# A change to a kernel

A Trainium2 kernel in Tile. Each change is traced through the code before it is run; then its result is given, and at the end why.

## The inputs

From the reference program:

~~~python
D_MODEL = 1024
BATCH = 1
SEQ = 256
DEPTH = 2
HEAD_DIM = 64
N_HEADS = D_MODEL // HEAD_DIM
SB_HEADS = N_HEADS // 2
NSA_HEADS = N_HEADS - SB_HEADS
NSA_KV_GROUPS = 2
FOX_HEADS = N_HEADS
CMP_LEN = 32
CMP_STRIDE = 16
SEL_LEN = 64
SEL_TOP = 16
WINDOW = 512
N_BRANCH = 3
Q_BLOCK = 128
ROPE_THETA = 500000.0
ROT_DIM = HEAD_DIM // 4
D_FF = 256 * ((8 * D_MODEL // 3 + 255) // 256)
CONV_WIDTH = 3
NORM_EPS = 1e-6
N_EVEN = (DEPTH + 1) // 2
N_ODD = DEPTH // 2
SB_W = SB_HEADS * HEAD_DIM
NSA_QW = NSA_HEADS * HEAD_DIM
NSA_KVW = NSA_KV_GROUPS * HEAD_DIM
EVEN_SPLITS = (SB_W, SB_W, SB_W, NSA_QW) + (NSA_KVW,) * 6 + (NSA_HEADS * N_BRANCH,)
EVEN_IN = sum(EVEN_SPLITS)
FOX_W = FOX_HEADS * HEAD_DIM
ODD_SPLITS = (FOX_W, FOX_W, FOX_W, FOX_HEADS)
ODD_IN = sum(ODD_SPLITS)
N_A_LAYERS = DEPTH // 2
N_B_LAYERS = DEPTH - N_A_LAYERS
D_FF_2 = 2816
A_HEADS = 8
A_KEY_DIM = 128
A_VAL_DIM = D_MODEL // A_HEADS
A_FORGET_DIM = A_HEADS * A_KEY_DIM
A_CHUNK = 64
B_GROUPS = 3
def setup_inputs(seed=0):
    out = dict(first_inputs(seed))
    for name, value in second_inputs(seed + 1).items():
        if name != "x":
            out[name + "_2"] = value
    return out
def setup_inputs(seed=0):
    import zlib
    import numpy as np
    out = dict(_drawn_inputs(seed))
    spreads = {}
    factors = {'ev_cmp_pos_k': 8.0, 'ffn_conv_b': 3.286, 'k_gain_2': 4.075, 'b_q_gain_2': 3.897}
    for name, (base, spread) in spreads.items():
        noise = np.random.default_rng([zlib.crc32(name.encode()), seed]).standard_normal(out[name].shape)
        drawn = base * np.exp(spread * noise) if base else spread * noise
        out[name] = jnp.asarray(drawn.astype(out[name].dtype))
    for name, factor in factors.items():
        out[name] = (out[name] * factor).astype(out[name].dtype)
    return out
~~~

## The kernel

This version passes the check below. Parts that the changes do not touch are left out, as marked.

~~~python
import math
from contextlib import ExitStack
import numpy as np
import concourse.bass as bass
import concourse.tile as tile
from concourse import mybir
from concourse._compat import with_exitstack
F32 = mybir.dt.float32
F32R = mybir.dt.float32r
BF16 = mybir.dt.bfloat16
U32 = mybir.dt.uint32
AF = mybir.ActivationFunctionType
ALU = mybir.AluOpType
AX = mybir.AxisListType
P = 128
T = 256
KC = 8
D = 1024
FF = 2816
NF = 22
EPS = 1e-6
BIG = -1e30
SETLE = "natural_log_exp_and_others"
HLEV = (128, 64, 32, 16, 8, 4)
DIL = ((128, 1), (512, 4), (2048, 16))
def _t5_bucket(dist):
    dist = np.asarray(dist, np.int32)
    large = 16 + (np.log(np.maximum(dist, 1) / 16) / math.log(2048 / 16) * 16).astype(np.int32)
    return np.where(dist < 16, dist, np.minimum(large, 31)).astype(np.int32)
def _constants():
# ... lines 31 to 66 left out
    for g, (w, dil) in enumerate(DIL):
        okd = (dist >= 0) & (dist <= w) & (dist % dil == 0)
        b = _t5_bucket(np.clip(dist, 0, 255))
        for n in range(384):
            if okd[n]:
                hot[b[n], g, n] = 1.0
            else:
                hot[32, g, n] = BIG
    c["hot"] = hot.reshape(P, 1152)
# ... lines 76 to 85 left out
def _layout(parts):
    off, at = {}, 0
    for n, w in parts:
        off[n] = (at, w)
        at += w
    return off, at
C_PARTS = [("ident", 128), ("cmask", 256), ("smask", 512), ("utri", 128), ("cos", 256), ("sin", 256),
           ("rot", 128), ("cmpadd", 30), ("cmpone", 30), ("lmask", 320), ("bmask", 128), ("hot", 1152), ("sel", 16), ("esel", 256)]
C_OFF, C_W = _layout(C_PARTS)
G_NAMES = ["an0", "an1", "fn0", "fn1", "fin", "g00", "g01", "g02", "g10", "g11", "g12", "kvn"]
P_PARTS = ([(n, 8) for n in G_NAMES] + [("cw0", 66), ("cw1", 66), ("cb0", 22), ("cb1", 22), ("og", 1), ("kg", 3),
           ("qg", 3), ("lb", 16), ("bf", 1), ("gw", 192)])
P_OFF, P_W = _layout(P_PARTS)
def _pieces():
    out = []
    def mat(name, src, k0, nk, cols):
        out.append((name, src, k0, nk, cols))
    def cols(c0, n=256):
        return np.arange(c0, c0 + n)
    def ffn(tag, src_in, src_out):
        for m in range(0, NF, 2):
            mat((tag, "g", m), src_in, 0, 8, cols(m * P))
            mat((tag, "u", m), src_in, 0, 8, cols(FF + m * P))
        for m in range(0, KC, 2):
            for k0, nk in ((0, 8), (8, 8), (16, 6)):
                mat((tag, "o", m, k0), src_out, k0, nk, cols(m * P))
    def wout(tag, src):
        for m in range(0, KC, 2):
            mat((tag, "o", m), src, 0, 6, cols(m * P))
        mat((tag, "p"), src, 6, 2, cols(0, 1024))
    for u in range(2):
        for n, c0 in (("sq", 0), ("sk", 512), ("sv", 1024)):
            mat(("ev", n, u), "ev_w_in", 0, 8, cols(c0 + 256 * u))
    mat(("ev", "cmp"), "ev_w_in", 0, 8, cols(2048))
# ... lines 120 to 146 left out
PIECES = _pieces()
PIECE_AT = {}
# ... lines 149 to 152 left out
W_SIZE = _at
class Net:
    def __init__(self, ctx, tc, wall, xin, consts, params, cmpw, pe, fw, rel, out, stop):
# ... lines 156 to 160 left out
        pool = lambda n, b, **k: ctx.enter_context(tc.tile_pool(name=n, bufs=b, **k))
        self.cp = pool("cp", 1)
        self.rawp = pool("rawp", 2)
        self.wp = pool("wp", 3)
        self.tp = pool("tp", 3)
        self.sp = pool("sp", 4)
        self.ps, self.psn = None, 0
        self.par = self.cp.tile([P, P_W], F32, name="par")
        nc.scalar.dma_start(self.par[:, :96], params[:, :96])
        nc.scalar.dma_start(self.par[:, 96:], params[:, 96:])
        self.x = self.cp.tile([P, KC, T], F32, name="x")
        self.xH = self.cp.tile([P, KC, T], F32R, name="xH")
        self.xL = self.cp.tile([P, KC, T], F32R, name="xL")
        self.lazy = {}
        self.ones = self.cp.tile([P, 1], F32, name="ones")
        nc.vector.memset(self.ones[:], 1.0)
        self.zb = self.cp.tile([P, T], BF16, name="zb")
        nc.gpsimd.memset(self.zb[:], 0.0)
    @property
    def ident(self):
        if "ident" not in self.lazy:
            self.lazy["ident"] = self.const("ident")
        return self.lazy["ident"]
    def const(self, name, pool=None, rows=P):
        o, w = C_OFF[name]
        t = (pool or self.cp).tile([P, w], F32, name="c_" + name)
        self.nc.scalar.dma_start(t[:rows], self.consts[:rows, o:o + w])
        return t
    def p(self, name, i=None):
        o, w = P_OFF[name]
        return self.par[:, o:o + w] if i is None else self.par[:, o + i:o + i + 1]
    def banks(self, ctx, **tags):
        assert sum(tags.values()) <= 8
        self.psn += 1
        self.ps = ctx.enter_context(self.tc.tile_pool(name=f"ps{self.psn}", bufs=1, space=bass.MemoryType.PSUM,
                                                      reuse_waits="tile"))
        self.tags = tags
        self.small = "sm" if "sm" in tags else "PT"
    def psum(self, shape=(P, 512), tag="mm"):
        t = self.ps.tile([P, 512], F32, name="ps_" + tag, tag=tag, bufs=self.tags[tag])
        n = int(np.prod(shape[1:]))
        v = t[:shape[0], :n]
        if len(shape) == 3:
            v = v.rearrange("p (a b) -> p a b", a=shape[1])
        elif len(shape) == 4:
            v = v.rearrange("p (a b c) -> p a b c", a=shape[1], b=shape[2])
        return v
    def w(self, *key):
        nc = self.nc
        at, nk, nc_ = PIECE_AT[key]
        n = nk * nc_
        raw = self.rawp.tile([P, 2048], F32, name="raw", tag="raw")
        nc.sync.dma_start(raw[:, :n], bass.AP(tensor=self.wall.tensor, offset=at, ap=[[n, P], [1, n]]))
        H = self.wp.tile([P, 2048], F32R, name="wH", tag="wH")
        L = self.wp.tile([P, 2048], F32R, name="wL", tag="wL")
        nc.scalar.copy(H[:, :n], raw[:, :n])
        nc.vector.tensor_sub(L[:, :n], raw[:, :n], H[:, :n].bitcast(F32))
        r = lambda t: t[:, :n].rearrange("p (a b) -> p a b", a=nk)
        return r(H), r(L)
    def mm3(self, out, A, B, start, stop):
        nc = self.nc
        nc.tensor.matmul(out, A[0], B[0], start=start, stop=False)
        nc.tensor.matmul(out, A[0], B[1], start=False, stop=False)
        nc.tensor.matmul(out, A[1], B[0], start=False, stop=stop)
    def gemm_a(self, out, W, j, X=None, n=P):
        XH, XL = X or (self.xH, self.xL)
        for c in range(KC):
            s = slice(j * P, j * P + n)
            self.mm3(out, (W[0][:, c, s], W[1][:, c, s]), (XH[:, c, :], XL[:, c, :]), c == 0, c == KC - 1)
    def gemm_b(self, out, W, tt, X=None):
        XH, XL = X or (self.xH, self.xL)
        s = slice(tt * P, (tt + 1) * P)
        for c in range(KC):
            self.mm3(out, (XH[:, c, s], XL[:, c, s]), (W[0][:, c, :], W[1][:, c, :]), c == 0, c == KC - 1)
    def split(self, H, L, src):
        self.nc.scalar.copy(H, src)
        self.nc.vector.tensor_sub(L, src, H.bitcast(F32))
    def mm(self, out, l, r, start=True, stop=True, **k):
        self.nc.tensor.matmul(out, l, r, start=start, stop=stop, **k)
    def split_x(self, m, gain, XH=None, XL=None):
        nc = self.nc
        XH, XL = (self.xH if XH is None else XH), (self.xL if XL is None else XL)
        g = gain[:, m:m + 1]
        nc.scalar.activation(XH[:, m, :], self.x[:, m, :], AF.Copy, scale=g)
        nc.vector.scalar_tensor_tensor(XL[:, m, :], self.x[:, m, :], g, XH[:, m, :].bitcast(F32),
                                       op0=ALU.mult, op1=ALU.subtract)
    def square_x(self, m, acc, gain=None):
        nc = self.nc
        sc = 1.0 if gain is None else gain[:, m:m + 1]
        if m == 0:
            nc.scalar.activation(acc[:], self.x[:, m, :], AF.Square, scale=sc)
        else:
            sq = self.tp.tile([P, T], F32, name="sq")
            nc.scalar.activation(sq[:], self.x[:, m, :], AF.Square, scale=sc)
            nc.vector.tensor_add(acc[:], acc[:], sq[:])
    def new_acc(self, name="acc"):
        return self.tp.tile([P, T], F32, name=name, bufs=2)
    def rsqrt_tiny(self, dst, m, shape):
        nc = self.nc
        n = int(np.prod(shape))
        t = self.sp.tile([P, 64], F32, name="rs_t")
# ... lines 262 to 272 left out
    def mean_sq(self, acc, n=1024.0):
        nc = self.nc
        p = self.psum((P, 2), self.small)
        for tt in range(2):
            self.mm(p[:, tt:tt + 1], acc[:, tt * P:(tt + 1) * P], self.ones[:])
        m = self.sp.tile([P, 2], F32, name="ms")
        nc.vector.tensor_scalar(m[:], p, 1.0 / n, EPS, ALU.mult, ALU.add)
        return m
    def load_exp_ln(self):
        ins = self.nc.scalar.preload_act_table_set(SETLE)
        ins = getattr(ins, "ins", ins)
        if self.last_silu is not None:
            self.tc.add_manual_dep(ins, self.last_silu.name,
                                   mybir.DependencyInfo(mybir.DependencyClass.NoSync, mybir.DependencyReason.DATA),
                                   reason="table")
        return ins
    def after(self, inst, ins):
        self.tc.add_manual_dep(getattr(inst, "ins", inst), ins.name,
                               mybir.DependencyInfo(mybir.DependencyClass.NoSync, mybir.DependencyReason.DATA),
                               reason="table")
    def bcast_r(self, r, name="R"):
        nc = self.nc
        p = self.psum((P, T), self.small)
        for tt in range(2):
            self.mm(p[:, tt * P:(tt + 1) * P], r[:, tt:tt + 1].to_broadcast([P, P]), self.ident[:])
        R = self.sp.tile([P, T], F32, name=name, bufs=2)
        nc.vector.tensor_copy(R[:], p)
        return R
    def norm(self, acc):
        tab = self.load_exp_ln()
        with self.tc.issue_after(tab):
            m = self.mean_sq(acc)
            r = self.sp.tile([P, 2], F32, name="Rn", bufs=3)
            self.rsqrt_tiny(r[:], m[:], (2,))
        return r, self.bcast_r(r)
    def ffn(self, tag, acc, alpha, conv, done, first=None):
        nc, tc = self.nc, self.tc
        with ExitStack() as ctx:
            self.banks(ctx, mm=6, sm=2)
            hp = ctx.enter_context(tc.tile_pool(name="h_" + tag, bufs=1))
            fp = ctx.enter_context(tc.tile_pool(name="f_" + tag, bufs=3))
            hH = hp.tile([P, NF, T], F32R, name="hH")
            hL = hp.tile([P, NF, T], F32R, name="hL")
            R = None
            if conv is not None:
                pads = []
                for i in range(3):
                    a = hp.tile([P, 2, T + 2], F32, name=f"pad{i}")
# ... lines 321 to 323 left out
            for m in range(0, NF, 2):
                g, u = self.psum((P, 2, T)), self.psum((P, 2, T))
                for o, n in ((g, "g"), (u, "u")):
                    W = self.w(tag, n, m)
                    for j in range(2):
                        self.gemm_a(o[:, j, :], W, j)
                if R is None:
                    R = first() if first else self.norm(acc)[1]
                Rb = R[:, None, :].to_broadcast([P, 2, T])
                t2 = fp.tile([P, 2, T], F32, name="t2")
                if conv is None:
                    t1 = fp.tile([P, 2, T], F32, name="t1")
                    nc.vector.tensor_mul(t1[:], g, Rb)
                else:
                    a = pads[(m // 2) % 3]
                    nc.vector.tensor_mul(a[:, :, 2:], g, Rb)
                    t1 = fp.tile([P, 2, T], F32, name="t1")
# ... lines 341 to 352 left out
            for m in range(0, KC, 2):
                o = [self.psum((P, T)) for _ in range(2)]
                for k0, nk in ((0, 8), (8, 8), (16, 6)):
                    W = self.w(tag, "o", m, k0)
                    for j in range(2):
                        for c in range(nk):
                            k = k0 + c
                            s = slice(j * P, (j + 1) * P)
                            self.mm3(o[j], (W[0][:, c, s], W[1][:, c, s]), (hH[:, k, :], hL[:, k, :]),
                                     k == 0, k == NF - 1)
                for j in range(2):
                    x = self.x[:, m + j, :]
                    if alpha == 1.0:
                        nc.vector.tensor_add(x, o[j], x)
                    else:
                        nc.vector.scalar_tensor_tensor(x, o[j], alpha, x, op0=ALU.mult, op1=ALU.add)
                    done(m + j)
    def wout(self, tag, oH, oL, done):
        nc = self.nc
        for m in range(0, KC, 2):
            W = self.w(tag, "o", m)
            o = self.psum((P, 2, T))
            for j in range(2):
                s = slice(j * P, (j + 1) * P)
                for c in range(6):
                    self.mm3(o[:, j, :], (W[0][:, c, s], W[1][:, c, s]), (oH[:, c, :], oL[:, c, :]), c == 0, c == 5)
            nc.vector.tensor_add(self.x[:, m:m + 2, :], o, self.x[:, m:m + 2, :])
        W = self.w(tag, "p")
        for m in range(0, KC, 2):
            o = self.psum((P, 2, T))
            for j in range(2):
                s = slice((m + j) * P, (m + j + 1) * P)
                for c in range(2):
                    self.mm3(o[:, j, :], (W[0][:, c, s], W[1][:, c, s]), (oH[:, 6 + c, :], oL[:, 6 + c, :]),
# ... lines 387 to 390 left out
    def scores(self, q, k, extra=None):
        S = self.psum((P, 384), "S")
        self.mm(S[:, 0:256], q[:, 128:256], k, stop=extra is None)
        if extra is not None:
            extra(S[:, 0:256], 256)
        self.mm(S[:, 256:384], q[:, 0:128], k[:, 0:128], stop=extra is None)
        if extra is not None:
            extra(S[:, 256:384], 128)
        return S
    def softmax(self, Sl, masks, scale, sums, joint=False):
        nc = self.nc
        n = len(Sl)
        Pt = self.ap.tile([P, n * 384], F32, name=f"Pt{n}")
        A = lambda i: Pt[:, i * 256:(i + 1) * 256]
        B = lambda i: Pt[:, n * 256 + i * 128:n * 256 + (i + 1) * 128]
        mx = self.sp.tile([P, 2, n], F32, name=f"mx{n}")
# ... lines 407 to 411 left out
        if joint:
            nm = self.sp.tile([P, 2], F32, name="nmj")
# ... lines 414 to 419 left out
        else:
            nm = self.sp.tile([P, 2, n], F32, name=f"nm{n}")
# ... lines 422 to 427 left out
    def zero_bank(self, o):
        self.mm(o, self.zb[:, 0:P], self.zb[:], skip_group_check=True)
    def transpose_p(self, AB):
        nc = self.nc
        A, B = AB
        pp = self.psum((P, 384), "PT")
        for i, s in enumerate((A[:, 128:256], B, A[:, 0:128])):
            nc.tensor.transpose(pp[:, i * P:(i + 1) * P], s, self.ident[:])
        PT = self.ap.tile([P, 384], F32, name="PT", bufs=4)
        nc.scalar.copy(PT[:], pp)
        return PT
    def pv(self, o, v0, v1, PT, fresh=True):
        k = {} if fresh else {"skip_group_check": True}
        self.mm(o[:, 1], PT[:, 256:384], v0, start=fresh, stop=not fresh, **k)
        self.mm(o[:, 1], PT[:, 0:128], v1, start=False, stop=True, **k)
        self.mm(o[:, 0], PT[:, 128:256], v0, start=fresh, stop=True, **k)
    def scale_out(self, o, sm, H, L, rev=False):
        nc = self.nc
        rs = self.sp.tile([P, 2, 2], F32, name="rs2")
        nc.vector.reciprocal(rs[:], sm[:])
        on = self.ap.tile([P, 2, P], F32, name="on")
        v = lambda z: z.rearrange("p t (a d) -> p (t a) d", d=64)
        nc.vector.tensor_mul(v(on[:]), v(o), rs[:].rearrange("p t a -> p (t a)")[:, :, None].to_broadcast([P, 4, 64]))
        self.heads_out(on, H, L, rev)
    def heads_out(self, on, H, L, rev=False):
        nc = self.nc
        p = self.psum((P, T), "PT")
        for tt in range(2):
            nc.tensor.transpose(p[:, tt * P:(tt + 1) * P], on[:, tt], self.ident[:])
        if rev:
            r = lambda z: z.rearrange("p (t n) -> p t n", t=2)[:, :, ::-1]
            H, L = r(H), r(L)
            p = p.rearrange("p (t n) -> p t n", t=2)
        nc.scalar.copy(H, p)
        nc.vector.tensor_sub(L, p, H.bitcast(F32))
    def even(self, acc, done):
        nc, tc = self.nc, self.tc
        with ExitStack() as ctx:
            self.banks(ctx, mm=3, S=2, PT=2, o=1)
            cp = ctx.enter_context(tc.tile_pool(name="e_c", bufs=1))
            self.ap = ap = ctx.enter_context(tc.tile_pool(name="e_a", bufs=2))
            oH = cp.tile([P, KC, T], F32R, name="oH")
            oL = cp.tile([P, KC, T], F32R, name="oL")
            Rn = R = None
            K = {}
            def consts():
                for n in ("utri", "cmask", "cos", "sin", "rot", "cmpadd", "cmpone"):
                    K[n] = self.const(n, cp)
                K["nones"] = cp.tile([P, P], F32, name="nones")
                nc.gpsimd.memset(K["nones"][:], -1.0)
                K["smb"] = cp.tile([P, 512], BF16, name="smb")
                smask = ap.tile([P, 512], F32, name="smask", tag="Pt2")
# ... lines 480 to 482 left out
                K["idb"] = cp.tile([P, P], BF16, name="idb")
                nc.vector.tensor_copy(K["idb"][:], self.ident[:])
                K["pe"] = cp.tile([P, 2, 16], F32, name="pe")
                nc.scalar.dma_start(K["pe"][:], self.pe)
                K["cw"] = cp.tile([P, 2, 16, 64], F32, name="cw")
                nc.scalar.dma_start(K["cw"][:], self.cmpw)
                K["esel"] = self.const("esel", cp, rows=32)
            SB = {}
            def start():
                nonlocal Rn, R
                Rn, R = self.norm(acc)
                consts()
            def rope(dst, src, cs, sn, n):
                r = self.psum((P, n), "PT")
                self.mm(r, K["rot"][:], src)
                t = ap.tile([P, 512], F32, name="rp_t", tag="kT")
                if n == 512:
                    v = lambda z: z.rearrange("p (a b) -> p a b", a=2)
                    c2, s2 = (z[:, None, :].to_broadcast([P, 2, T]) for z in (cs, sn))
                else:
                    v = lambda z: z
                    c2, s2 = cs, sn
# ... lines 505 to 509 left out
            def project(*key):
                o = self.psum((P, 2, T))
                W = self.w("ev", *key)
                for j in range(2):
                    if key[0] in ("sv", "vs"):
                        self.gemm_b(o[:, j, :], W, j)
                    else:
                        self.gemm_a(o[:, j, :], W, j)
                return o
            def roped(o, name):
                s = ap.tile([P, 2, T], F32, name="rp_s", tag="qT")
                r = cp.tile([P, 2, T], F32, name=name)
                nc.vector.tensor_mul(s[:], o, R[:, None, :].to_broadcast([P, 2, T]))
                rope(fl(r), fl(s), K["cos"][:], K["sin"][:], 512)
                return r
            def natural(o, dst):
                for tt in range(2):
                    nc.scalar.activation(dst[:, tt, :], o[:, tt, :], AF.Copy, scale=Rn[:, tt:tt + 1])
            def gates():
                gw = cp.tile([P, KC, 24], F32, name="gw")
                g0 = self.p("an0")
                nc.vector.tensor_mul(gw[:], self.p("gw").rearrange("p (c g) -> p c g", c=KC),
                                     g0[:, :, None].to_broadcast([P, KC, 24]))
                gp = self.psum((P, 2, 24), "PT")
                for tt in range(2):
                    for c in range(KC):
                        self.mm(gp[:, tt, :], self.x[:, c, tt * P:(tt + 1) * P], gw[:, c, :], c == 0, c == KC - 1)
                gate = cp.tile([P, 2, 24], F32, name="gate")
                ge = cp.tile([P, 2, 24], F32, name="ge")
                nc.vector.tensor_mul(ge[:], gp, Rn[:, :, None].to_broadcast([P, 2, 24]))
                nc.scalar.activation(ge[:], ge[:], AF.Exp, scale=-1.0)
                nc.vector.tensor_scalar(ge[:], ge[:], 1.0, None, ALU.add)
                nc.vector.reciprocal(gate[:], ge[:])
                return gate[:].rearrange("p t (h b) -> p t h b", b=3)
            def compress(kv):
                Y = cp.tile([P, 2, 2, T], F32, name="kx")
# ... lines 546 to 553 left out
                for s in range(2):
# ... lines 555 to 559 left out
                    t = cp.tile([32, 64], F32, name=f"kcb{s}")
# ... lines 561 to 564 left out
                kcn = cp.tile([P, 15], F32, name="kcn")
                for g in range(2):
                    nc.scalar.copy(kcn[64 * g:64 * g + 64, :], pk[:, 16 * g:16 * g + 15])
                kc = cp.tile([P, 15], F32, name="kcr")
# ... lines 569 to 572 left out
                vcz = cp.tile([P, P], F32, name="vcz")
                nc.scalar.copy(vcz[:], vt.rearrange("p a b -> p (a b)"))
                return kc, vcz
            def compressed(qr, kc, gview):
# ... lines 577 to 582 left out
                Pc = cp.tile([P, 2, 8, 32], F32, name="Pc")
                nc.gpsimd.memset(Pc[:], 0.0)
                ce = cp.tile([P, 2, 8, 15], F32, name="ce")
                cv = lambda z: z[:].rearrange("p (t c) -> p t c", t=2)
                bc = lambda z, tt: z[:, tt, None, :].to_broadcast([P, 8, 15])
                cm = cp.tile([P, 16], F32, name="cm")
# ... lines 589 to 601 left out
                cr = cp.tile([P, 2, 4, 2], F32, name="cr")
# ... lines 603 to 607 left out
                PcT = cp.tile([P, 2, T], F32, name="PcT")
# ... lines 609 to 615 left out
            def nsa(j):
                o = self.psum((P, 2, P), "o")
                self.zero_bank(o.rearrange("p a b -> p (a b)"))
                for a in range(2):
# ... lines 620 to 623 left out
                    sm = self.sp.tile([P, 2, 2], F32, name="sm2")
                    ABs = self.softmax(Sl, [K["cmask"], K["cmask"]], 0.125, sm)
                    rs = self.sp.tile([P, 2, 2], F32, name="rs2")
                    nc.vector.reciprocal(rs[:], sm[:])
                    nc.vector.tensor_mul(rs[:], rs[:], gview[:, :, h, 1:3])
                    for b in range(2):
# ... lines 630 to 632 left out
                        PT = self.transpose_p(ABs[b])
# ... lines 634 to 639 left out
                on = ap.tile([P, 2, P], F32, name="on")
                nc.scalar.copy(on[:], o)
                self.heads_out(on, oH[:, 4 + j, :], oL[:, 4 + j, :])
            def stick_in(u):
                qT = ap.tile([P, 2, T], F32, name="qT")
                kT = ap.tile([P, 2, T], F32, name="kT")
                vN = ap.tile([P, 2, T], F32, name="vN")
                q, k, v = (project(n, u) for n in ("sq", "sk", "sv"))
                if R is None:
                    start()
                Rb = R[:, None, :].to_broadcast([P, 2, T])
                nc.vector.scalar_tensor_tensor(qT[:], q, 0.125, Rb, op0=ALU.mult, op1=ALU.mult)
                nc.vector.tensor_mul(kT[:], k, Rb)
                natural(v, vN)
                SB[u] = qT, kT, vN
            def stick(u, j):
# ... lines 656 to 658 left out
                for a in range(2):
                    rows = slice(64 * a, 64 * a + 64)
                    Z = self.psum((P, 512), "S")
# ... lines 662 to 667 left out
                    sp = ap.tile([P, 384], F32, name="sb_sp", tag="PT", bufs=4)
                    t = ap.tile([P, 384], F32, name="sb_t", tag="Pt2")
# ... lines 670 to 676 left out
                    aT = ap.tile([P, 384], F32, name="PT", bufs=4)
# ... lines 678 to 681 left out
                on = ap.tile([P, 2, P], F32, name="on")
# ... lines 683 to 691 left out
            vs = cp.tile([P, 2, T], F32, name="vs")
# ... lines 693 to 698 left out
    def fox(self, acc, done):
        nc, tc = self.nc, self.tc
        with ExitStack() as ctx:
            self.banks(ctx, mm=3, S=2, PT=2, o=1)
            cp = ctx.enter_context(tc.tile_pool(name="x_c", bufs=1))
            self.ap = ap = ctx.enter_context(tc.tile_pool(name="x_a", bufs=2))
            oH = cp.tile([P, KC, T], F32R, name="oH")
            oL = cp.tile([P, KC, T], F32R, name="oL")
            cmask = self.const("cmask", cp)
            self_ = self.const("sel", cp)
            sel = cp.tile([P, 16], F32R, name="selr")
            nc.scalar.copy(sel[:], self_[:])
            fr = cp.tile([P, KC, P], F32, name="fr")
# ... lines 712 to 714 left out
            fH = cp.tile([P, KC, P], F32R, name="fH")
            fL = cp.tile([P, KC, P], F32R, name="fL")
            self.split(fH[:], fL[:], fr[:])
            onesr = cp.tile([P, T], F32, name="onesr")
            nc.gpsimd.memset(onesr[:], 1.0)
            CF = cp.tile([P, T], F32R, name="CF")
            Rn = R = None
            for u in range(4):
                q, k, v = self.psum((P, 2, T)), self.psum((P, 2, T)), self.psum((P, 2, T))
                for o, n in ((q, "q"), (k, "k")):
                    W = self.w("fx", n, u)
# ... lines 726 to 730 left out
                W = self.w("fx", "v", u)
                for tt in range(2):
                    self.gemm_b(v[:, tt, :], W, tt)
                if u == 0:
                    Rn, R = self.norm(acc)
                    fs = cp.tile([P, T], F32, name="fs")
                    ft = cp.tile([P, T], F32, name="ft")
                    cum = cp.tile([P, T], F32, name="cum")
# ... lines 739 to 750 left out
                qT = ap.tile([P, 2, T], F32, name="qT")
                kT = ap.tile([P, 2, T], F32, name="kT")
                vN = ap.tile([P, 2, T], F32, name="vN")
# ... lines 754 to 757 left out
                for j in range(2):
# ... lines 759 to 763 left out
                        def extra(S, n, h=h, rows=rows):
                            self.mm(S, sel[rows, h:h + 1].to_broadcast([64, P]), CF[rows, 0:n], start=False)
                        Sl.append(self.scores(qT[rows, j, :], kT[rows, j, :], extra))
                    sm = self.sp.tile([P, 2, 2], F32, name="sm2")
                    ABs = self.softmax(Sl, [cmask, cmask], 0.125, sm)
                    for a in range(2):
                        PT = self.transpose_p(ABs[a])
# ... lines 771 to 774 left out
    def hgrn(self, acc, done):
        nc, tc = self.nc, self.tc
        with ExitStack() as ctx:
            self.banks(ctx, mm=4, S=2, PT=1, o=1)
            cp = ctx.enter_context(tc.tile_pool(name="r_c", bufs=1))
            self.ap = ap = ctx.enter_context(tc.tile_pool(name="r_a", bufs=2))
            oH = cp.tile([P, KC, T], F32R, name="oH")
            oL = cp.tile([P, KC, T], F32R, name="oL")
# ... lines 783 to 787 left out
            for i in range(4):
                s = cp.tile([P, 3, P], F32, name=f"ST{i}")
# ... lines 790 to 793 left out
            lt = cp.tile([P, 4, 8], F32, name="lt")
            lb, omlb, nomlb, lbc = (cp.tile([P, 8], F32, name=n) for n in ("lb", "omlb", "nomlb", "lbc"))
# ... lines 796 to 807 left out
            for u in range(4):
                pf, pq, pg, pi = (self.psum((P, 2, T)) for _ in range(4))
                for o, n in ((pf, "f"), (pq, "q"), (pg, "g")):
                    W = self.w("hg", n, u)
                    for j in range(2):
                        self.gemm_a(o[:, j, :], W, j)
                W = self.w("hg", "i", u)
# ... lines 815 to 819 left out
                raw = ap.tile([P, 2, 2, T], F32, name="qg")
                sg = ap.tile([P, 3, 2, T], F32, name="sig", bufs=1)
                nc.vector.tensor_mul(sg[:, 0], pf, Rb)
                nc.vector.tensor_mul(raw[:, 0], pq, Rb)
                nc.vector.tensor_mul(raw[:, 1], pg, Rb)
                nc.vector.tensor_scalar(sg[:, 0], sg[:, 0], -40.0, None, ALU.max)
                nc.vector.tensor_scalar(sg[:, 1:3], raw[:], -40.0, None, ALU.max)
                nc.scalar.activation(sg[:], sg[:], AF.Exp, scale=-1.0)
                nc.scalar.activation(sg[:], sg[:], AF.Ln, bias=1.0)
                nc.scalar.activation(sg[:], sg[:], AF.Exp, scale=-1.0)
                nc.vector.tensor_mul(raw[:], raw[:], sg[:, 1:3])
                vN = ap.tile([P, 2, T], F32, name="vN")
                for tt in range(2):
                    nc.scalar.activation(vN[:, tt, :], pi[:, tt, :], AF.Copy, scale=Rn[:, tt:tt + 1])
                kk = ap.tile([P, 2, T], F32, name="kk", bufs=1)
                cum = ap.tile([P, 2, T], F32, name="cum", bufs=1)
                for a in range(2):
# ... lines 837 to 839 left out
                    lf = ap.tile([P, T], F32, name="lf", bufs=1)
                    nc.scalar.activation(lf[:], sg[:, 0, a], AF.Ln, scale=omlb[:, h:h + 1], bias=lbc[:, h:h + 1])
                    nc.vector.tensor_tensor_scan(cum[:, a], self.ones[:].to_broadcast([P, T]), lf[:], 0.0, ALU.mult, ALU.add)
                fl = lambda z: z.rearrange("p a t -> p (a t)")
                qv, kv, cf = fl(raw[:, 0]), fl(kk[:]), fl(cum[:])
                X = ap.tile([P, 8, 2 * T], F32, name="X")
                x4 = lambda z: z.rearrange("p (b i) -> p b i", i=4)
                cm = x4(cf)[:, :, 1]
                half = lambda z, hh: z.rearrange("p (b r i) -> p b r i", r=2, i=hh)
                G = ap.tile([P, 6, 2 * T // 4], F32, name="G", bufs=1)
# ... lines 850 to 865 left out
                X = X[:].rearrange("p n (a t) -> p a n t", a=2)
                rr = self.sp.tile([P, 4], F32, name="hr")
                m4 = self.sp.tile([P, 4], F32, name="hm")
                onat = []
                for a in range(2):
                    ST = STs[nst % 4]
# ... lines 872 to 874 left out
                    def level(dst, n):
                        nb = P // (2 * HLEV[n])
                        for tt in range(2):
                            xt = X[:, a, n, tt * P:(tt + 1) * P]
                            self.mm(dst[:, tt, :].rearrange("p (b i) -> p b i", b=nb), xt,
                                    xt.rearrange("p (b r i) -> p b r i", b=nb, r=2)[:, :, 1, :])
                    def merge(src, n):
                        nb = P // (2 * HLEV[n])
                        dv = ST[:, 0:3:2, :].rearrange("p t (b r i) -> p t b r i", b=nb, r=2)[:, :, :, 1, :]
                        mv = lmv[:, n - 1, :].rearrange("p (b i) -> p b i", b=nb)
                        sv = src.rearrange("p t (b i) -> p t b i", b=nb)
                        for tt in range(2):
                            nc.vector.copy_predicated(dv[:, tt], mv, sv[:, tt])
# ... lines 888 to 890 left out
                    for tt in range(2):
                        s = slice(tt * P, (tt + 1) * P)
                        self.mm(s0[:, 2 + tt, :], X[:, a, 7, s], X[:, a, 6, s])
                    for n in range(1, 5):
                        level(s1[:, n - 1], n)
                    nc.scalar.copy(ST[:, 1, :], s0[:, 0, :])
                    merge(l4, 5)
                    nc.vector.copy_predicated(ST[:, 0:3:2, :], bmv[:, None, :].to_broadcast([P, 2, P]), s0[:, 2:4, :])
                    for n in range(1, 5):
                        merge(s1[:, n - 1], n)
                    o = self.psum((P, 2, P), "o")
                    vh = slice(a * P, (a + 1) * P)
                    self.mm(o[:, 0, :], ST[:, 0, :], vN[:, 0, vh])
                    self.mm(o[:, 1, :], ST[:, 1, :], vN[:, 0, vh], stop=False)
                    self.mm(o[:, 1, :], ST[:, 2, :], vN[:, 1, vh], start=False)
                    on = ap.tile([P, 2, P], F32, name="on", bufs=2)
                    nc.scalar.copy(on[:], o)
                    for tt in range(2):
                        sq = ap.tile([P, P], F32, name="osq", bufs=1)
                        nc.scalar.activation(sq[:], on[:, tt, :], AF.Square,
                                             accum_out=m4[:, 2 * a + tt:2 * a + tt + 1])
                    onat.append(on)
                nc.vector.tensor_scalar(m4[:], m4[:], 1.0 / 128, EPS, ALU.mult, ALU.add)
                self.rsqrt_tiny(rr[:], m4[:], (4,))
                pT = self.psum((P, 2, T), "PT")
                for a in range(2):
                    for tt in range(2):
# ... lines 918 to 920 left out
                of = ap.tile([P, 2, T], F32, name="of", bufs=1)
                nc.vector.scalar_tensor_tensor(of[:], pT, self.p("og"), raw[:, 1], op0=ALU.mult, op1=ALU.mult)
                self.split(oH[:, 2 * u:2 * u + 2, :], oL[:, 2 * u:2 * u + 2, :], of[:])
            self.wout("hg", oH, oL, done)
    def dilated(self, acc, kH, kL, Rkv, done):
        nc, tc = self.nc, self.tc
        with ExitStack() as ctx:
            self.banks(ctx, mm=2, S=3, PT=2, o=1)
            cp = ctx.enter_context(tc.tile_pool(name="d_c", bufs=1))
            self.ap = ap = ctx.enter_context(tc.tile_pool(name="d_a", bufs=2))
            gp = ctx.enter_context(tc.tile_pool(name="d_g", bufs=3))
            oH = cp.tile([P, KC, T], F32R, name="oH")
            oL = cp.tile([P, KC, T], F32R, name="oL")
            Rn = None
            for u in range(4):
                G = []
                for g in range(3):
                    q, k, v = (self.psum((P, 2, T)) for _ in range(3))
                    W = self.w("dl", "q", u, g)
                    for tt in range(2):
                        self.gemm_b(q[:, tt, :], W, tt)
                    for o, n in ((k, "k"), (v, "v")):
                        W = self.w("dl", n, u, g)
                        for tt in range(2):
                            self.gemm_b(o[:, tt, :], W, tt, (kH, kL))
                    if Rn is None:
                        Rn, _ = self.norm(acc)
                        RM = cp.tile([P, 2, 2], F32, name="RM")
                        RS = cp.tile([P, 2, 2], F32, name="RS")
                        for i, r in enumerate((Rn, Rkv)):
                            nc.vector.tensor_mul(RM[:, i], r[:], r[:])
                            nc.vector.tensor_scalar(RS[:, i], r[:], 0.125 if i == 0 else 1.0, None, ALU.mult)
                        nc.vector.tensor_scalar(RM[:], RM[:], 1.0 / 64, None, ALU.mult)
                    bt = gp.tile([P, 4, T], F32, name="bt", bufs=3)
                    nc.scalar.dma_start(bt[:], bass.AP(tensor=self.scr.tensor,
                                                       offset=self.scr.offset + (g * 16 + 4 * u) * 384,
                                                       ap=[[1, P], [384, 4], [1, T]]))
                    ss = self.sp.tile([P, 2, 2, 4], F32, name="ss")
                    rs = self.sp.tile([P, 2, 2, 4], F32, name="rsh")
                    raw = []
                    for i, o in enumerate((q, k)):
                        r = ap.tile([P, 2, T], F32, name=f"qk{i}")
                        nc.scalar.copy(r[:], o)
                        raw.append(r)
                        sq = ap.tile([P, 2, T], F32, name="sqh")
                        nc.scalar.activation(sq[:], r[:], AF.Square)
                        nc.vector.tensor_reduce(ss[:, i].rearrange("p a b -> p (a b)"),
                                                sq[:].rearrange("p t (h d) -> p (t h) d", d=64), AX.X, ALU.add)
                    ssf = ss[:].rearrange("p i t h -> p (i t) h")
                    rsf = rs[:].rearrange("p i t h -> p (i t) h")
# ... lines 971 to 974 left out
                    qT = gp.tile([P, 2, T], F32, name="qT")
                    kT = gp.tile([P, 2, T], F32, name="kT")
                    vN = gp.tile([P, 2, T], F32, name="vN")
                    for i, (o, dst, gn) in enumerate(((raw[0], qT, "qg"), (raw[1], kT, "kg"))):
                        n = ap.tile([P, 2, T], F32, name="qn", tag="sqh")
                        nc.vector.tensor_mul(n[:].rearrange("p t (h d) -> p (t h) d", d=64),
                                             o[:].rearrange("p t (h d) -> p (t h) d", d=64),
                                             rs[:, i].rearrange("p t h -> p (t h)")[:, :, None].to_broadcast([P, 8, 64]))
                        tp = self.psum((P, 2, 2, P), "PT")
                        for j in range(2):
                            for tt in range(2):
                                nc.tensor.transpose(tp[:, j, tt, :], n[:, tt, j * P:(j + 1) * P], self.ident[:])
                        dv = dst[:].rearrange("p j (t n) -> p (j t) n", t=2)
                        if i == 0:
                            dv = dv[:, :, ::-1]
                        nc.scalar.activation(dv, tp.rearrange("p j t n -> p (j t) n"), AF.Copy, scale=self.p(gn, g))
                    for tt in range(2):
                        nc.scalar.activation(vN[:, tt, :], v[:, tt, :], AF.Copy, scale=Rkv[:, tt:tt + 1])
                    G.append((qT, kT, vN, bt))
                for j in range(2):
                    o = self.psum((P, 2, P), "o")
                    self.zero_bank(o.rearrange("p a b -> p (a b)"))
                    sm = self.sp.tile([P, 2, 2], F32, name="sm2")
                    for a in range(2):
                        rows = slice(64 * a, 64 * a + 64)
                        hl = 2 * j + a
                        Sl = [self.scores(qT[rows, j, :], kT[rows, j, :]) for qT, kT, _, _ in G]
                        ABs = self.softmax(Sl, [bt[:, hl, :] for _, _, _, bt in G], 1.0, sm[:, :, a:a + 1], joint=True)
                        s = slice(hl * 64, hl * 64 + 64)
                        for g in range(3):
                            PT = self.transpose_p(ABs[g])
                            vN = G[g][2]
                            self.pv(o[:, :, 64 * a:64 * a + 64], vN[:, 0, s], vN[:, 1, s], PT, False)
                    self.scale_out(o, sm, oH[:, 2 * u + j, :], oL[:, 2 * u + j, :], rev=True)
            self.wout("dl", oH, oL, done)
    def bias_scratch(self):
        nc, tc = self.nc, self.tc
        dp = self.ctx.enter_context(tc.tile_pool(name="scr", bufs=1, space=bass.MemoryType.DRAM))
        scr = dp.tile([48, 384], F32, name="scr")
        self.scr = scr[:]
        with ExitStack() as ctx:
            self.banks(ctx, mm=1)
            cp = ctx.enter_context(tc.tile_pool(name="b_c", bufs=1))
            hot = self.const("hot", cp, rows=33)
            rel = cp.tile([33, 48], F32, name="rel")
            nc.vector.memset(rel[:], 1.0)
            nc.scalar.dma_start(rel[:32, :], self.rel)
            for g in range(3):
                pb = self.psum((16, 384), "mm")
                self.mm(pb, rel[:, 16 * g:16 * g + 16], hot[:33, g * 384:(g + 1) * 384])
                sb = cp.tile([16, 384], F32, name=f"sb{g}")
                nc.vector.tensor_copy(sb[:], pb)
                nc.scalar.dma_start(scr[16 * g:16 * g + 16, :], sb[:])
    def finish(self):
        self.nc.sync.dma_start(self.out, self.x[:])
    def run(self):
# ... lines 1031 to 1033 left out
        def done_with(gain):
            def done(m):
                self.split_x(m, self.p(gain))
                if m == 0:
                    st["acc"] = self.new_acc()
                self.square_x(m, st["acc"])
            return done
# ... lines 1041 to 1055 left out
        gc = self.cp.tile([P, 8], F32, name="gc")
        nc.vector.tensor_mul(gc[:], self.p("fin"), self.p("g00"))
        def done_fin(m):
            self.split_x(m, gc)
            if m == 0:
                st["acc"], st["acc2"] = self.new_acc(), self.new_acc("acc2")
            self.square_x(m, st["acc"])
            self.square_x(m, st["acc2"], self.p("fin"))
        self.ffn("f1", st["acc"], 1.0, 1, done_fin)
        def first():
# ... lines 1066 to 1068 left out
            t = self.sp.tile([P, 2], F32, name="r12")
            r2 = self.sp.tile([P, 2], F32, name="r2")
# ... lines 1071 to 1075 left out
            R = self.bcast_r(r2, "R12")
# ... lines 1077 to 1093 left out
        kvp = self.ctx.enter_context(self.tc.tile_pool(name="kvp", bufs=1))
        kH = kvp.tile([P, KC, T], F32R, name="kH")
        kL = kvp.tile([P, KC, T], F32R, name="kL")
# ... lines 1097 to 1099 left out
        def first_kv():
            rn, R = self.norm(st["acc"])
            Rk["n"] = kvp.tile([P, 2], F32, name="Rkv")
            nc.vector.tensor_copy(Rk["n"][:], rn[:])
            return R
# ... lines 1105 to 1110 left out
        def done_out(m):
            nc.sync.dma_start(self.out[:, m, :], self.x[:, m, :])
        self.ffn("s11", st["acc"], 0.5, None, done_out)
    def mean_sq_raw(self, acc):
        nc = self.nc
        p = self.psum((P, 2), self.small)
        for tt in range(2):
            self.mm(p[:, tt:tt + 1], acc[:, tt * P:(tt + 1) * P], self.ones[:])
        m = self.sp.tile([P, 2], F32, name="ms2")
        nc.vector.tensor_scalar(m[:], p, 1.0 / 1024, None, ALU.mult)
        return m
@with_exitstack
def kernel_body(ctx: ExitStack, tc: tile.TileContext, wall, xin, consts, params, cmpw, pe, fw, rel, out,
                             stop=None):
    Net(ctx, tc, wall, xin, consts, params, cmpw, pe, fw, rel, out, stop).run()
# ... lines 1126 to 1145 left out
    def put(name, a):
        o, w = P_OFF[name]
        par[:a.shape[0], o:o + w] = a.reshape(a.shape[0], -1)
# ... lines 1149 to 1180 left out
_OUTS = [((1, 256, 1024), "float32")]
def build(arrays, stop=None):
    import concourse.bacc as _bacc
    nc = _bacc.Bacc("TRN2", target_bir_lowering=False, num_devices=1)
    args = []
    for name, a in arrays.items():
        args.append(nc.dram_tensor(f"in_{name}_dram", a.shape, mybir.dt.from_np(a.dtype), kind="ExternalInput").ap())
    args.append(nc.dram_tensor("out_0_dram", (P, KC, T), F32, kind="ExternalOutput").ap())
    with tile.TileContext(nc) as tc:
        kernel_body(tc, *args, stop=stop)
    return nc
def kernel(**inputs):
    from concourse.bass_utils import run_bass_kernel_spmd as _run
    arrays = {k: np.ascontiguousarray(v) for k, v in _lay({k: np.asarray(v) for k, v in inputs.items()}).items()}
    nc = build(arrays)
    r = _run(nc, [{f"in_{k}_dram": v for k, v in arrays.items()}], core_ids=[0])
    o = np.asarray(r.results[0]["out_0_dram"])
    return np.ascontiguousarray(o.transpose(2, 1, 0).reshape(1, T, D))
~~~

## The check

Each version is built for the chip and then run in the instruction-level simulator with its race detector on. The run must end, and the outputs must be finite and agree with the reference within bounds. A version can fail by a data race, a semaphore race, a deadlock, NaN or inf, wrong values, a read of memory that it has not written, or a refusal by the build. The simulator fills memory that was never written with NaN and refuses most reads of bytes that still belong to an earlier tile. Tile gives a tile its slot at its first write; tiles of one tag take their slots in the order in which the code first writes them, while other ready work may be reordered; a deadlock over slots is found when the kernel is built. The race detector takes semaphore waits and drains, with what follows from them, as order. Queue order serves between TensorE's matmuls and transposes, except in the row-tile case below; on another engine it does not order a compute instruction's write after an earlier compute instruction's read, whatever the distance. It also counts as data races, when nothing orders them, two engines on one PSUM bank and 32-partition quadrant, reads included; two matmuls from different row tiles of one tiling mode into one bank and quadrant; and two Pool instructions in which different Q7 cores both read or both write the same 16 partitions, the cores being counted from each operand's start partition. A wait on an engine's compute instruction covers its earlier compute instructions. Most reads of SBUF or PSUM bytes last written under another tensor's name are refused, padding included.

## Change 1, to the kernel above

~~~diff
--- before.py
+++ after.py
@@ -250,7 +250,7 @@
         if m == 0:
             nc.scalar.activation(acc[:], self.x[:, m, :], AF.Square, scale=sc)
         else:
-            sq = self.tp.tile([P, T], F32, name="sq")
+            sq = self.tp.tile([P, T], F32, name="sq", bufs=2)
             nc.scalar.activation(sq[:], self.x[:, m, :], AF.Square, scale=sc)
             nc.vector.tensor_add(acc[:], acc[:], sq[:])
     def new_acc(self, name="acc"):
@@ -951,7 +951,7 @@
                             nc.vector.tensor_mul(RM[:, i], r[:], r[:])
                             nc.vector.tensor_scalar(RS[:, i], r[:], 0.125 if i == 0 else 1.0, None, ALU.mult)
                         nc.vector.tensor_scalar(RM[:], RM[:], 1.0 / 64, None, ALU.mult)
-                    bt = gp.tile([P, 4, T], F32, name="bt", bufs=3)
+                    bt = gp.tile([P, 4, T], F32, name="bt", bufs=2)
                     nc.scalar.dma_start(bt[:], bass.AP(tensor=self.scr.tensor,
                                                        offset=self.scr.offset + (g * 16 + 4 * u) * 384,
                                                        ap=[[1, P], [384, 4], [1, T]]))
~~~

### Trace

1. The diff has two hunks. Hunk 1, in `square_x`: the tile `sq` of pool `tp` (default 3 buffers) gets `bufs=2`; shape [P, 256] F32, 1 KiB per partition, tag "sq". Hunk 2, in `dilated`: the tile `bt` of pool `gp` ("d_g", default 3) goes from `bufs=3` to `bufs=2`; shape [P, 4, 256] F32, 4 KiB per partition, tag "bt". No PSUM bank, index or shape changes. Both hunks shrink SBUF.

2. Hunk 1, lifetimes of `sq`. For m = 1..7 each call writes `sq` by `nc.scalar.activation(sq[:], ..., AF.Square)` and reads it by `nc.vector.tensor_add(acc[:], acc[:], sq[:])`. No reference outlives the call. With two slots, m=1 takes slot 0, m=2 slot 1, and m=3 needs the release of m=1's tile, which depends only on m=1's `tensor_add`.

3. Could that release wait on something later? The `tensor_add` of m=1 needs `acc` from m=0 and its own `sq`. The `acc` tile is first written at m=0 with `bufs=2`, ahead of it in the code. In `done_fin` two calls share tag "sq": at m=1 they take slots 0 and 1, at m=2 they take 0 and 1 again, each after its own add. The adds go into `acc` and `acc2`, both written at m=0. Nothing waits on a later `sq`, so the chain always advances. Tile generates the wait of ScalarE on VectorE for the reused slot.

4. Hunk 2, lifetimes of `bt`. Inside `for u in range(4)`, the loop `for g in range(3)` makes one `bt` per g, fills it by `nc.scalar.dma_start(bt[:], ...)`, and ends in `G.append((qT, kT, vN, bt))`. The readers come after the g loop: `ABs = self.softmax(Sl, [bt[:, hl, :] for _, _, _, bt in G], 1.0, sm[:, :, a:a + 1], joint=True)`. Three tiles of tag "bt" are therefore live together, while two slots exist.

5. Trip u=0 by hand. g=0: the DMA takes slot 0. g=1: slot 1. g=2: the DMA is the first write of the third `bt` and needs a free slot. The tile of g=0 is released after all its accessors, which include the softmax for hl = 0..3, in the j and a loops after g=2.

6. Does the softmax over g=0's mask really depend on the third tile? The body of `softmax` is partly left out, but `n = len(Sl)` is 3 and one call receives all three masks; `mx` is [P, 2, 3], and `joint` produces one `nmj` of [P, 2], a value common to all groups. Even if the reads of group 0 for hl=0 were to come before those of group 2, the release of g=0's tile needs its last read, at hl=3 (j=1, a=1).

7. Can that last read at hl=3 run without g=2's mask? The `Sl` for each call holds three score tiles of tag "S", and the banks are `S=3`. The call for hl=1 needs the three "S" banks of hl=0 freed, and these are freed only once the softmax of hl=0 has read them all, including the group 2 scores combined with group 2's mask. Also, `scores` for G[2] reads `qT` and `kT` of g=2, which do not depend on `bt`. The group 2 step of hl=0 needs the third `bt`, so its bank is not released; the third score of hl=1 then has no bank, and hl=3 is never reached.

8. The cycle is thus: the DMA of g=2 waits for the release of g=0's `bt`; that waits for softmax at hl=3; that waits through the "S" banks for softmax at hl=0; that waits for the DMA of g=2. Could Python rebinding of `bt` free the slot early? `G` keeps the tile, and the releases depend on all accessors, as the later reads are traced on it. Premature reuse, with stale mask data, is thereby excluded.

9. Are the siblings intact? `qT`, `kT`, `vN` use `gp` with its default 3, and are not altered. They match the three live groups, which confirms that three is the needed count. `raw` tiles are per-g and unaffected.

10. Other outcomes: a space refusal is excluded, since SBUF use falls by 1 KiB and 4 KiB. A data race on the slot is closed by the tracked release. The remaining place, `sq`, closed in step 3.

11. The forecast is a slot deadlock in `dilated` at u=0, g=2, certain on every schedule, found when the kernel is built: two slots for three masks that a joint softmax holds at once. Hunk 1 is harmless. The left-out softmax lines could alter this only if they did not read the masks, which the arguments make implausible.

Verdict before the run: it deadlocks (chance of passing: 2 in 100).

### Result

The version deadlocked.

~~~text
DeadlockException: Deadlock detected!
Tile bt_15921 (needed by I-15922, InstDMACopy from kernel.py::955) is waiting for a slot of tag 'bt' (without tag= or offset=, a tile's tag is its name) of pool 'd_g' (bufs=2); all of that tag's slots are held by bt_15501, bt_15711.
Tile ps_o_16074 (needed by I-16075, InstMatmult from kernel.py::239) is waiting for a slot of tag 'o' of pool 'ps10' (bufs=1); all of that tag's slots are held by ps_o_15966.
Tile ps_S_16080 (needed by I-16081, InstMatmult from kernel.py::239) is waiting for a slot of tag 'S' of pool 'ps10' (bufs=3); all of that tag's slots are held by ps_S_15975, ps_S_16023, ps_S_16077.
Tile Pt3_16086 (needed by I-16088, InstCustomDveAnt from kernel.py::408) is waiting for a slot of tag 'Pt3' (without tag= or offset=, a tile's tag is its name) of pool 'd_a' (bufs=2); all of that tag's slots are held by Pt3_15978, Pt3_16026.
Tile vN_16373 (needed by I-16390, InstActivation from kernel.py::992) is waiting for a slot of tag 'vN' (without tag= or offset=, a tile's tag is its name) of pool 'd_g' (bufs=3); all of that tag's slots are held by vN_15527, vN_15737, vN_15947.
Tile sqh_16563 (needed by I-16564, InstActivation from kernel.py::966) is waiting for a slot of tag 'sqh' (without tag= or offset=, a tile's tag is its name) of pool 'd_a' (bufs=2); all of that tag's slots are held by qn_16374, qn_16382.
Tile ps_mm_16602 (needed by I-16611, InstMatmult from kernel.py::222) is waiting for a slot of tag 'mm' of pool 'ps10' (bufs=2); all of that tag's slots are held by ps_mm_16184, ps_mm_16394.
Tile wH_17033 (needed by I-17035, InstTensorCopy from kernel.py::216) is waiting for a slot of tag 'wH' (without tag= or offset=, a tile's tag is its name) of pool 'wp' (bufs=3); all of that tag's slots are held by wH_16607, wH_16661, wH_16715.
[cut]
~~~

## Why change 1 failed

Another version passed the same check. Against the failing version (the hunks that bear on the fault; 8 others are left out):

~~~diff
--- before.py
+++ after.py
@@ -951,7 +954,7 @@
                             nc.vector.tensor_mul(RM[:, i], r[:], r[:])
                             nc.vector.tensor_scalar(RS[:, i], r[:], 0.125 if i == 0 else 1.0, None, ALU.mult)
                         nc.vector.tensor_scalar(RM[:], RM[:], 1.0 / 64, None, ALU.mult)
-                    bt = gp.tile([P, 4, T], F32, name="bt", bufs=2)
+                    bt = gp.tile([P, 4, T], F32, name="bt", bufs=3)
                     nc.scalar.dma_start(bt[:], bass.AP(tensor=self.scr.tensor,
                                                        offset=self.scr.offset + (g * 16 + 4 * u) * 384,
                                                        ap=[[1, P], [384, 4], [1, T]]))
~~~

In `dilated`, each trip of `for g in range(3)` makes one `bt`, fills it by `nc.scalar.dma_start(bt[:], ...)` and keeps it in `G`. After that loop, every `softmax(Sl, [bt[:, hl, :] for _, _, _, bt in G], 1.0, ..., joint=True)` takes all three masks, for hl = 0 to 3. Three tiles are live together and `bufs=2` gives two slots. The message shows it: `bt_15921` waits for a slot while `bt_15501` and `bt_15711` hold both.

Neither holder can be released before its last reader, the softmax of hl=3. That reader is never reached. The softmaxes of hl=0 and hl=1 lack the third mask, so `Pt3_15978` and `Pt3_16026` likely stay held, and `Pt3_16086`, the tile of hl=2, gets no slot. `ps_o_16074`, which the second `j` needs, likewise waits for `ps_o_15966`. The waits on `vN_16373`, `ps_mm_16602` and `wH_17033` are likely later work queued behind the same cycle.

The rule comes from the code and the message: a tag needs as many slots as tiles that must be live together before the first can be released. The repair restores `bufs=3` on `bt`, one slot per member of `G`. That cures the cycle, since each of the three DMAs then has a slot before any softmax of the same `u` must finish.

On a chip. The build stops while the instructions are being ordered, so no program exists and nothing reaches a chip.

The trace in hindsight. The forecast was right. Steps 4 and 5 decided it: three `bt` tiles in `G`, two slots, and readers only after the g loop.

Step 7 is false in "the third score of hl=1 then has no bank". By tile order, the held banks are likely the third score of hl=0 (`ps_S_15975`), the third of hl=1 (`ps_S_16023`) and the first of hl=2 (`ps_S_16077`). The score without a bank is `ps_S_16080`, the second of hl=2. The premise of step 7, that hl=1 needs all three "S" banks of hl=0 freed, is false too: by the same order `ps_S_15975` is still held while all three scores of hl=1 have had a bank. Step 8 repeats the route "through the "S" banks"; the two `Pt3` slots block as well.

Steps 6, 7 and 11 rested partly on the left-out body of `softmax`. The printed part of the message names no wait on `sq`, which agrees with step 3; the printed hunk of the passing version does not show how many buffers `sq` has there.

To carry over. When a change lowers `bufs` on a tile that a loop stores in a list, count how many tiles the readers after the loop need at once, and where the last read of the first one stands. Fewer slots than that count is a cycle if the missing tile's data is needed before that last read.
